# A change to a kernel

A Trainium2 kernel in raw Bass. Each change is traced through the code before it is run; then its result is given, and at the end why.

## The inputs

From the reference program:

~~~python
D_MODEL = 1024
BATCH = 1
SEQ = 512
DEPTH = 1
HEAD_DIM = 128
N_HEADS = D_MODEL // HEAD_DIM
GDN_HEADS = N_HEADS // 2
NSA_HEADS = N_HEADS - GDN_HEADS
GDN_WIDTH = GDN_HEADS * HEAD_DIM
NSA_WIDTH = NSA_HEADS * HEAD_DIM
GDN_CONV = 4
GDN_CHUNK = 64
CMP_BLOCK = 32
CMP_STRIDE = 16
SEL_BLOCK = 64
N_SELECT = 16
WINDOW = 512
Q_BLOCK = 128
D_FF = 2816
FFN_CONV = 3
N_GATES = 3
IN_SPLITS = (GDN_WIDTH, GDN_WIDTH, GDN_WIDTH, GDN_WIDTH, GDN_HEADS, GDN_HEADS,
             NSA_WIDTH, HEAD_DIM, HEAD_DIM, HEAD_DIM, HEAD_DIM, HEAD_DIM, HEAD_DIM,
             N_GATES * NSA_HEADS)
N_IN = 4 * GDN_WIDTH + 2 * GDN_HEADS + NSA_WIDTH + 6 * HEAD_DIM + N_GATES * NSA_HEADS
EPS = 1e-6
NEG_INF = -1e30
FORCE_BONUS = 1e4
POOL_WIDTH = D_MODEL // 2
POOL_GROUPS = 4
POOL_GROUP_WIDTH = POOL_WIDTH // POOL_GROUPS
POOL_WINDOWS = (2, 4, 8, 16)
CONV_WIDTH = D_MODEL // 2
CONV_KERNEL = 31
N_BRANCHES = 2
IN_WIDTH = POOL_WIDTH + 2 * CONV_WIDTH + N_BRANCHES * D_MODEL
def setup_inputs(seed=0):
    out = dict(first_inputs(seed))
    for name, value in second_inputs(seed + 1).items():
        if name != "x":
            out[name + "_2"] = value
    return out
def setup_inputs(seed=0):
    import zlib
    import numpy as np
    out = dict(_drawn_inputs(seed))
    spreads = {}
    factors = {'norm1_w': 8.0,
     'gdn_out_norm_w': 8.0,
     'nsa_q_norm_w': 8.0,
     'nsa_k_norm_cmp': 45.268,
     'nsa_k_norm_slc': 21.926,
     'nsa_k_norm_win': 8.0,
     'cmp_k_pos': 45.818,
     'cmp_k_w1': 2.761,
     'cmp_k_w2': 2.863,
     'cmp_v_pos': 64.0,
     'norm2_w': 7.225,
     'ffn_conv_b': 7.922,
     'ada_b_2': 5.859,
     'norm1_g_2': 5.164,
     'b_in_2': 64.0,
     'pool_scale_2': 20.548,
     'dw_bias_2': 64.0,
     'conv_ln_g_2': 58.104,
     'conv_ln_b_2': 200.0,
     'norm2_g_2': 32.64}
    for name, (base, spread) in spreads.items():
        noise = np.random.default_rng([zlib.crc32(name.encode()), seed]).standard_normal(out[name].shape)
        drawn = base * np.exp(spread * noise) if base else spread * noise
        out[name] = __import__('jax').numpy.asarray(drawn.astype(out[name].dtype))
    for name, factor in factors.items():
        out[name] = (out[name] * factor).astype(out[name].dtype)
    return out
~~~

## The kernel

This version passes the check below. Parts that the changes do not touch are left out, as marked.

~~~python
import numpy as np
import concourse.bass as bass
from concourse import mybir
from contextlib import ExitStack
F32 = mybir.dt.float32
U32 = mybir.dt.uint32
ALU = mybir.AluOpType
ACT = mybir.ActivationFunctionType
X = mybir.AxisListType.X
P = 128
S = 512
D = 1024
KT = D // P
NC = S // P
# ... lines 15 to 19 left out
NCMP = (S - 32) // 16 + 1
CMP_L, CMP_STRIDE = 32, 16
FF = 2816
FT = FF // P
SLOTS = 4
WIDE = FF // 2
LEVELS = 7
MANY = 14
# ... lines 28 to 35 left out
SB = TOPK // BATCH
HF = S // 2
TILE = HEADS * SB
def _cols(widths):
    out, at = {}, 0
    for name, w in widths:
        out[name] = (at, at + w)
# ... lines 43 to 50 stand in the diff
    ("kn_cmp", 1), ("kn_slc", 1), ("kn_win", 1), ("pos_k", CMP_L), ("pos_v", CMP_L), ("fconv", 2 * FT * 3),
    ("fbias", 2 * FT), ("b_in", 28), ("pscale", 4), ("dw", 4 * TAPS), ("dwb", 4), ("lng", 4), ("lnb", 4)])
# ... lines 53 to 58 stand in the diff
    FIRST[_n] = _at
    _at += _b
SLOTS2 = 3
EARLY = 8
CHUNK = 8
CHUNKS = -(-FT // CHUNK)
def ffn_at(i):
# ... lines 66 to 89 left out
def weight_order():
    order = [("w_in_2", 0, m) for m in range(28)] + [("branch", 0, m) for m in range(KT)]
    order += [("w_out_2", 0, m) for m in range(KT)] + [("query", 0, m) for m in range(EARLY)]
    for p in range(NC * TILE):
        order += [("query", 0, m) for m, q in QUERY_AT[0].items() if q == p]
        order += [("up", 1, b) for b, q in enumerate(UP_AT) if q == p]
        order += [("down", 1, d) for d, q in enumerate(DOWN_AT) if q == p]
# ... lines 97 to 114 left out
        self.at = dict(self.n)
# ... lines 116 to 123 left out
def build(nc, a, out):
    ctx = ExitStack()
    with ctx:
# ... lines 127 to 131 left out
        ring = sb("ring", [P, SLOTS, WIDE])
        const = sb("const", [P, NCONST])
        param = sb("param", [P, NPARAM])
# ... lines 135 to 139 left out
        silc = sb("silc", [P, 2, KT])
        AR = 33328
        arena = sb("arena", [P, AR])
        def area(at, *dims):
            n = int(np.prod(dims))
            assert at + n <= AR, (at, n)
            v = arena[:, at:at + n]
            names = "abcde"[:len(dims)]
            if len(dims) == 1:
                return v
            return v.rearrange("p (" + " ".join(names) + ") -> p " + " ".join(names),
                               **dict(zip(names[1:], dims[1:])))
        def cst(name):
            return const[:, CONST[name][0]:CONST[name][1]]
        def par(name, i=0, n=1):
            b = PARAM[name][0] + i
            return param[:, b:b + n]
        def mat(name):
            return mats[:, MATS[name][0]:MATS[name][1]]
# ... lines 159 to 164 stand in the diff
        kswn = area(11264, 2, S)
        vrow = area(12288, NC, 2, HD)
        roww = area(13312, KT, NROW)
        cv = area(15520, 2, S)
        small = area(16544, NC, 20)
        sgm = area(16624, NC, 16)
        gsm = area(16688, 8, 16)
# ... lines 172 to 195 left out
        kcp = area(0, 2, CMP_L, NCMP)
        hid = area(19008, 2, NCMP)
        hidT = area(20320, 2, P)
        rsB = t2[:, 0, :]
        kct = area(19072, NCMP)
# ... lines 201 to 210 left out
        acc_2 = area(FT * S + 3072, 12, S)
        ring_2 = area(FT * S + 9216, SLOTS, 2 * S)
# ... lines 213 to 215 left out
        w2 = wring[:, 0:SLOTS2 * D].rearrange("p (j n) -> p j n", n=D)
# ... lines 217 to 261 left out
        dead = CONST["upper"][0]
        diag = const[:, dead:dead + NB * BATCH * P].rearrange("p (b k n) -> p b k n", b=NB, k=BATCH)
# ... lines 264 to 267 left out
        PS = ctx.enter_context(nc.psum_tensor("PS", [P, 8, S], F32))
# ... lines 269 to 280 left out
        ada_2_used = sem("ada_2_used")
# ... lines 282 to 286 left out
        ada_used = sem("ada_used")
# ... lines 288 to 326 left out
        inputs_loaded = sem("inputs_loaded")
        rest_loaded = sem("rest_loaded")
# ... lines 329 to 342 left out
        modcol_done = sem("modcol_done")
# ... lines 344 to 350 left out
        params_loaded = sem("params_loaded")
# ... lines 352 to 378 left out
        silu_c_ready = sem("silu_c_ready")
# ... lines 380 to 404 left out
        slot_ready = [sem(f"slot{j}_ready") for j in range(SLOTS)]
        slot_a_ready = [sem(f"ada_slot{j}_ready") for j in range(SLOTS)]
        slot_2_ready = [sem(f"ada_2_slot{j}_ready") for j in range(SLOTS)]
        row_landed = [sem(f"expert_row{j}_ready") for j in range(RING)]
        def evicted(t):
# ... lines 410 to 417 left out
                return fy_ready, 2 * FT + m + 1
            if name == "down":
                return x2_ready, KT + m + 1
            return q_ready, 16 * half + m + 1
        def bank(name, half, m):
            return 2 + TURN[name, half, m] % SLOTS2
        block = ctx.enter_context(nc.Block())
# ... lines 425 to 437 stand in the diff
                with sp.Fori(lo, blocks // SLOTS) as i:
                    for j in range(SLOTS):
                        sp.wait_ge(blocks_done, FIRST[name] + i * SLOTS + j - SLOTS + 1)
                        if name == "down":
                            src = a[name][bass.ds(i * 2 + j // 2, 1)].rearrange("o p n -> p (o n)")[:, (j % 2) * WIDE:(j % 2 + 1) * WIDE]
                        else:
                            src = a[name][bass.ds(i * SLOTS + j, 1)].rearrange("o p n -> p (o n)")
                        sp.dma_start(ring[:, j, :width], src).then_inc(slot_ready[j], 16)
            for t, (name, half, m) in enumerate(ORDER):
                if (name, half, m) == ("query", 1, KT):
                    sp.wait_ge(fin_ready, 1)
                    sp.dma_start(out[0], prow).then_inc(out_done, 16)
                if t < SLOTS2:
                    sp.wait_ge(blocks_done, FIRST["down"] + 13 + t)
                else:
                    sp.wait_ge(half_done, t - SLOTS2 + 1)
                if name == "down":
                    c, k = divmod(m, KT)
                    lo, hi = c * CHUNK * P, min(FT, (c + 1) * CHUNK) * P
                    sp.dma_start(w2[:, t % SLOTS2, 0:hi - lo], a[name][k][:, lo:hi]).then_inc(slot_ready[t % SLOTS2], 16)
                else:
                    sp.dma_start(w2[:, t % SLOTS2, :], a[name][m]).then_inc(slot_ready[t % SLOTS2], 16)
            for c in range(1, NC - 1):
                sp.wait_ge(fin_ready, c + 1)
                sp.dma_start(out[c], prow).then_inc(out_done, 16)
            for v in range(2):
                sp.wait_ge(fin_ready, NC + 1 + v)
                sp.dma_start(out[NC - 1][:, v * S:(v + 1) * S], prow[:, v * S:(v + 1) * S]).then_inc(out_done, 16)
            sp.wait_ge(out_done, 16 * (NC + 1))
        @block.tensor
        def _(pe):
            def mm(o, l, r, start=True, stop=True):
                return nc.tensor.matmul(o, l, r, start=start, stop=stop)
            def tiles(j, n=KT):
                return [ring[:, j, k * P:(k + 1) * P] for k in range(n)]
            def gemm(name, rhs, freed, base, first=0, last=None, h=None, n=S):
                last = dict((n, b) for n, b, _ in STREAM)[name] if last is None else last
                with pe.Fori(first // SLOTS, last // SLOTS) as i:
                    for j in range(SLOTS):
                        pe.wait_ge(slot_ready[j], 16 * (FIRST[name] // SLOTS) + 16 + i * 16)
                        pe.wait_ge(freed, base + i * SLOTS + j - 3)
                        for k, w in enumerate(tiles(j)):
                            if j == 0 and h is not None:
                                pe.wait_ge(h_ready, KT * h + k + 1)
                            ins = mm(PS[:, j, :n], w, rhs[:, k, :], k == 0, k == KT - 1)
                        ins.then_inc(blocks_done, 1)
            def norm(n, w=S):
                for k in range(KT):
                    pe.wait_ge(sq_ready, KT * n + k + 1)
                    mm(PS[:, 7, :w], ones, sq[:, k % 2, :w], k == 0, k == KT - 1).then_inc(sq_used, 1)
            def columns(src, blk, g):
# ... lines 489 to 497 stand in the diff
            for c in range(NC):
                for k in range(KT):
                    if c == 0:
# ... lines 501 to 506 stand in the diff
                mm(PS[0:MANY, b, :], cst("strip")[:, MANY - 1 - row:2 * MANY - 1 - row], sq[:, t % 2, :], t == first, t == final
                   ).then_inc(hm_used, 1)
            def spread(i, row, src, b, freed):
                pe.wait_ge(hm_normed, freed)
                mm(PS[:, b, :], ident[0:MANY, row:row + 1].to_broadcast([MANY, P]), src).then_inc(hm_bc, 1)
            def gate_sums():
                pe.wait_ge(g_ready, 1)
                mm(PS[:, 4, 0:16], cst("upper"), gsm[:, 5, :])
                mm(PS[:, 4, 16:32], ones, gsm[:, 5, :]).then_inc(gc_done, 1)
            def decay(h):
# ... lines 517 to 524 left out
                mm(PS[:, 2, :], ones, Ug[:, h, :, :].rearrange("p c n -> p (c n)"))
                mm(PS[:, 3, :], ones, Ib[:, h, :, :].rearrange("p c n -> p (c n)"))
# ... lines 527 to 533 left out
            def turn(i):
# ... lines 535 to 538 left out
                else:
                    pe.wait_ge(kv_done, i - 1)
                for c in range(NC):
                    t = slice(c * P, (c + 1) * P)
                    ins = nc.tensor.transpose(PS[:, 6 + i % 2, t], qkv[:, 8 + i if i < 4 else i, t], ident)
                ins.then_inc(tr_ready, 1)
            pe.wait_ge(row_evac, 2 * NC)
            for m in range(24):
                j = m % SLOTS
                b = j if m < 12 else m % 2
                pe.wait_ge(slot_ready[j], 16 * (m // SLOTS + 1))
                if m >= 14:
                    pe.wait_ge(zq_ready, m - 13)
                elif m >= 4:
                    pe.wait_ge(conv_ready, m - 3)
                for k, w in enumerate(tiles(j)):
                    ins = mm(PS[:, b, :], w, hT[:, k, :], k == 0, k == KT - 1)
# ... lines 556 to 566 stand in the diff
                if 2 <= m < 10:
                    many_sum(m - 2, 0, 7, 7)
                if 11 <= m < 19:
                    i = m - 11
                    if i == 0:
                        pe.wait_ge(hm_recip, 1)
                    spread(i, i // 2 + 4 * (i % 2), rs[0:MANY, 0, :], 7, i)
                if m in (13, 15, 17, 19):
                    decay((m - 13) // 2)
                if m >= 19:
                    for i in ((0,), (1, 2), (3, 4), (5, 6), (7,))[m - 19]:
                        turn(i)
            pe.wait_ge(zq_ready, 12)
            for h in range(NH):
                pe.wait_ge(am_ready, h + 1)
                for c in range(NC):
                    ins = nc.tensor.transpose(PS[:, h, c * P:(c + 1) * P], Am[:, h, c, :], ident)
# ... lines 584 to 599 left out
            with pe.Fori(0, LEVELS - 2) as i:
# ... lines 601 to 605 left out
            for h in range(NH):
                level(LEVELS - 1, h)
                if h:
                    second(LEVELS - 2, h - 1, True)
            second(LEVELS - 2, NH - 1, True)
            pe.wait_ge(tt_ready, NH * LEVELS)
# ... lines 612 to 620 left out
                ins.then_inc(uw_done, 1)
            pe.wait_ge(u_ready, NH)
            pe.wait_ge(w_ready, NH)
            def spread_b(i):
                if i == 0:
                    pe.wait_ge(hm_recip, 2)
                spread(8 + i, 8 + i, rsB[0:MANY, :], 6 + i % 2, 8 + max(0, i - 1))
            def compress(z):
                for b in range(4):
                    j = b
                    pe.wait_ge(slot_ready[j], 16 * (FIRST["cmp"] // SLOTS + z + 1))
                    for k in range(KT):
                        n = b * KT + k
                        ins = mm(PS[:NCMP, z, :P], kcp[:, z, n, :], ring[:, j, k * P:(k + 1) * P], n == 0, n == CMP_L - 1)
                    ins.then_inc(blocks_done, 1)
            for c in range(NC):
                t = slice(c * P, (c + 1) * P)
                pe.wait_ge(state_ready, NH * c + 1)
                for h in range(NH):
                    hh = slice(h * P, (h + 1) * P)
                    ins = mm(PS[:, 0, hh], wT[:, h, c, :], Sst[:, h, :])
# ... lines 642 to 665 left out
            for h in range(NH):
                many_sum(MANY + h, MANY, MANY + 3, 5)
# ... lines 668 to 670 left out
            compress(0)
            pe.wait_ge(hm_recip, 3)
            for h in range(NH):
                spread(MANY + h, 8 + h, rs[0:MANY, 0, :], 6 + h % 2, 13 + h)
            compress(1)
            for z in range(2):
                pe.wait_ge(hid_ready, z + 1)
                ins = nc.tensor.transpose(PS[:, 2 + z, :NCMP], hidT[:NCMP, z, :], ident[:NCMP, :NCMP])
            ins.then_inc(hid_turned, 1)
            pe.wait_ge(hid_ready, 4)
            pe.wait_ge(rest_loaded, 16)
            mm(PS[:, 0, :NCMP], mat("w2k"), hid[:, 0, :])
            mm(PS[:NCMP, 1, :HD], hid[:, 1, :], mat("w2v")).then_inc(kc_done, 1)
            pe.wait_ge(hs_ready, 1)
            mm(PS[:, 4, :NCMP], ones, sq[:, 0, :NCMP]).then_inc(hs_used, 1)
            pe.wait_ge(hs_normed, 1)
            pe.wait_ge(vc_ready, 1)
            def scores(n):
                c, h = divmod(n, NH)
                if n >= 1:
                    pe.wait_ge(sc_ready, n)
# ... lines 692 to 697 left out
                mm(PS[:, 4, :NCMP], q, kct[:, :NCMP]).then_inc(sc_done, 1)
            scores(0)
            scores(1)
            for n in range(NC * NH):
# ... lines 702 to 707 left out
                for k in range(c + 1):
                    nc.tensor.transpose(PS[:, 6, k * P:(k + 1) * P], Pm[:, n % 2, 0, k * P:(k + 1) * P], ident)
                for k in range(c + 1):
                    nc.tensor.transpose(PS[:, 7, k * P:(k + 1) * P], Pm[:, n % 2, 1, k * P:(k + 1) * P], ident)
                nc.tensor.transpose(PS[:NCMP, 5, P:2 * P], Pc[:, n % 2, :NCMP], ident
# ... lines 713 to 721 left out
                mm(o, vcr[:NCMP, :], PT[:NCMP, n % 2, 8, :], False, True).then_inc(av_done, 1)
# ... lines 723 to 728 left out
            pe.wait_ge(ff_ready, FT)
            for m in range(KT):
                if m == 1:
                    pe.wait_ge(ada_2_used, 4 * SLOTS)
                    for g in range(4):
                        columns(acc_2, 1, g)
                if m >= 4:
                    pe.wait_ge(x2_ready, m - 3)
                for u in range(2):
                    q = 2 * m + u
                    pe.wait_ge(slot_ready[q % SLOTS], 16 * ((FIRST["down"] + q) // SLOTS + 1))
                    for k in range(FT // 2):
                        kk = u * (FT // 2) + k
                        ins = mm(PS[:, m % 4, :HF], ring[:, q % SLOTS, k * P:(k + 1) * P], gT[:, kk, :], kk == 0, kk == FT - 1)
                    ins.then_inc(blocks_done, 1)
            norm(2, HF)
            pe.wait_ge(ada_2_used, 8 * SLOTS)
            pe.wait_ge(mod_ready, 3)
            for g in range(4, 8):
                columns(acc_2, 1, g)
            def weights(name, s, m):
                t = TURN[name, s, m]
                pe.wait_ge(slot_ready[t % SLOTS2], 16 * (FIRST["down"] // SLOTS + 4 + t // SLOTS2 + 1))
                if t >= SLOTS2:
                    pe.wait_ge(*evicted(t - SLOTS2))
                return [w2[:, t % SLOTS2, k * P:(k + 1) * P] for k in range(KT)]
            def expand(m):
                w = weights("up", 1, m)
                if m == 0:
                    pe.wait_ge(h_ready, KT * 3)
                for k in range(KT):
                    ins = mm(PS[:, bank("up", 1, m), :HF + 2], w[k], hf[:, k, :], k == 0, k == KT - 1)
                ins.then_inc(half_done, 1)
            def contract(c, m):
                w = weights("down", 1, c * KT + m)
# ... lines 764 to 766 left out
                for k in range(tiles_):
                    ins = mm(PS[:, bank("down", 1, c * KT + m), :HF], w[k], gc[:, c % 2, k, :], k == 0, k == tiles_ - 1)
                ins.then_inc(half_done, 1)
            def project(s, m):
                for k, w in enumerate(weights("w_in_2", s, m)):
# ... lines 772 to 782 left out
            def ln_mean(s):
                pe.wait_ge(dw_done, s + 1)
                pe.wait_ge(pscaled, 4 * s + 4)
                for g in range(4):
                    ins = mm(PS[:, 5, :HF], ones, yc[s][:, g, :], g == 0, g == 3)
                ins.then_inc(ln_sum1, 1)
            def ln_var(s):
                pe.wait_ge(ln_mu, s + 1)
                for g in range(4):
                    pe.wait_ge(ln_sq, 4 * s + g + 1)
                    ins = mm(PS[:, 5, :HF], ones, sq4[:, g, :], g == 0, g == 3)
                ins.then_inc(ln_sum2, 1)
            def branches(s, m):
                w = weights("branch", s, m)
# ... lines 797 to 805 left out
            def project_out(s, m):
                w = weights("w_out_2", s, m)
# ... lines 808 to 812 left out
            def square_sum(s, k):
# ... lines 814 to 818 left out
                mm(PS[:, 5, :HF], ones, sq4[:, k % 4, :], k == 0, k == KT - 1).then_inc(sq3_used, 1)
            def query(s, m):
                w = weights("query", s, m)
# ... lines 822 to 834 left out
            def turn_rows(c, half, b):
                for k in range(4):
                    ins = nc.tensor.transpose(PS[:, b, k * P:(k + 1) * P],
                                              hv[:, c // 2, 4 * half + k, (c % 2) * P:(c % 2 + 1) * P], ident)
# ... lines 839 to 857 left out
            def side_sum(c):
                pe.wait_ge(side_used, sides(TILE * (c + 1)))
                for v in range(2):
                    mm(PS[:, v, :], ident, side[:, v * S:(v + 1) * S], False, False)
            def broadcast_row(i):
                pe.wait_ge(hr_ready, 4)
                pe.wait_ge(brow_ready, i)
                for k in range(4):
                    n_ = 4 * (i % 2) + k
                    col = mod[:, 1, 40 + n_:41 + n_] if i < 2 else par("final", n_)
                    ins = mm(PS[:, 7, k * P:(k + 1) * P], col.to_broadcast([P, P]), ident)
                ins.then_inc(brow_done, 1)
            def turn_x(c, v):
# ... lines 871 to 873 left out
                for k in range(4):
                    ins = nc.tensor.transpose(PS[:, 7, k * P:(k + 1) * P], xT[:, 4 * v + k, c * P:(c + 1) * P], ident)
# ... lines 876 to 882 left out
            pe.wait_ge(ada_2_used, 12 * SLOTS)
            for g in range(8, 12):
                columns(acc_2, 1, g)
# ... lines 886 to 904 left out
            def beside(p):
# ... lines 906 to 944 left out
                if p in BROW_AT:
                    broadcast_row(BROW_AT.index(p))
# ... lines 947 to 961 left out
        def _(act):
            n = Count()
            A = nc.scalar.activation
            act.wait_ge(params_loaded, 16)
            A(silc[:, 0, :], par("c", 0, KT), ACT.Silu).then_inc(silu_c_ready, 1)
            act.wait_ge(silu_c_ready, n(silu_c_ready))
            A(silc[:, 1, :], par("c_2", 0, KT), ACT.Silu).then_inc(silu_c_ready, 1)
            act.wait_ge(silu_c_ready, n(silu_c_ready))
            def norm(z, col, shift, final=None, base=0, w=S, parts=None, done=0):
# ... lines 971 to 977 left out
                act.wait_ge(sq_used, KT * (z + 1))
                A(rs[:, 0, :w], PS[:, 7, :w], ACT.Sqrt, bias=eps, scale=1.0 / D).then_inc(std_ready, 1)
                act.wait_ge(std_ready, n(std_ready))
                act.wait_ge(mod_ready, min(z + 1, 3))
                for q, part in enumerate([hT] if parts is None else parts):
                    for k in range(KT):
                        act.wait_ge(normed, KT * (done + q) + k + 1)
                        h = part[:, k, :]
                        A(h, h, ACT.Identity, bias=shift(k), scale=eff[:, col, k:k + 1]).then_inc(h_ready, 1)
                        act.wait_ge(h_ready, n(h_ready))
            act.wait_ge(inputs_loaded, 32)
            norm(0, 0, lambda k: mod[:, 0, k:k + 1])
            for c in range(NC):
                act.wait_ge(rows_done, c + 1)
                A(vrow[:, c, :, :].rearrange("p z d -> p (z d)"), PS[:, c, :2 * HD], ACT.Copy).then_inc(row_evac, 1)
                act.wait_ge(row_evac, n(row_evac))
                A(small[:, c, :], PS[:, c, 2 * HD:NROW], ACT.Copy).then_inc(row_evac, 1)
                act.wait_ge(row_evac, n(row_evac))
            A(sgm, small[:, :, NH:], ACT.Sigmoid).then_inc(gate_sg, 1)
            act.wait_ge(gate_nz, 1)
            A(gsm[:, 2, :], gsm[:, 1, :], ACT.Exp).then_inc(gate_e, 1)
            act.wait_ge(gate_e, n(gate_e))
            A(gsm[:, 3, :], gsm[:, 2, :], ACT.Ln, bias=one).then_inc(gate_ln, 1)
# ... lines 1001 to 1005 left out
            def root_many(many, dst, b):
                act.wait_ge(hm_used, many)
                A(dst, PS[0:MANY, b, :], ACT.Sqrt, bias=eps[0:MANY], scale=cst("hscale")[0:MANY]).then_inc(hm_std, 1)
            for m in range(12):
# ... lines 1010 to 1017 left out
                if m == 9:
                    root_many(8, rs[0:MANY, 0, :], 7)
# ... lines 1020 to 1026 left out
            for m in range(12, 24):
                act.wait_ge(blocks_done, FIRST["w_in"] + m + 1)
                dst = mix[:, m - 12, :] if m < 20 else (kcvc[:, m - 20, :] if m < 22 else kswn[:, m - 22, :])
                A(dst, PS[:, m % 2, :], ACT.Silu if m < 16 else ACT.Copy).then_inc(zq_ready, 1)
# ... lines 1031 to 1039 left out
            with act.Fori(0, LEVELS - 2) as i:
# ... lines 1041 to 1043 left out
                n.leave(LEVELS - 2)
            for h in range(NH):
                keep_y(LEVELS - 2, h)
# ... lines 1047 to 1050 left out
            for c in range(NC):
# ... lines 1052 to 1054 left out
                if c == 2:
                    root_many(MANY, rsB[0:MANY, :], 5)
# ... lines 1057 to 1059 left out
            for h in range(NH):
                square_many(MANY + h, oT[:, h, :])
            root_many(MANY + NH, rs[0:MANY, 0, :], 5)
            for z in range(2):
                act.wait_ge(blocks_done, FIRST["cmp"] + 4 * (z + 1))
                A(hidT[:NCMP, z, :], PS[:NCMP, z, :P], ACT.Silu).then_inc(hid_ready, 1)
                act.wait_ge(hid_ready, n(hid_ready))
            act.wait_ge(hid_turned, 1)
            for z in range(2):
                A(hid[:, z, :], PS[:, 2 + z, :NCMP], ACT.Copy).then_inc(hid_ready, 1)
            act.wait_ge(kc_done, 1)
            A(kct[:, :NCMP], PS[:, 0, :NCMP], ACT.Copy).then_inc(kc_ready, 1)
            act.wait_ge(kc_ready, n(kc_ready))
            A(vcr[:NCMP, :], PS[:NCMP, 1, :HD], ACT.Copy).then_inc(vc_ready, 1)
            act.wait_ge(hm_used, MANY + NH)
            A(sq[:, 0, :NCMP], kct[:, :NCMP], ACT.Square).then_inc(hs_ready, 1)
            act.wait_ge(hs_used, 1)
            A(rs[:, 1, :NCMP], PS[:, 4, :NCMP], ACT.Sqrt, bias=eps, scale=1.0 / HD).then_inc(hs_std, 1)
            def exps(t):
# ... lines 1079 to 1085 left out
                A(Pc[:, t % 2, :NCMP], sc[:, t % 2, :NCMP], ACT.Exp, scale=SCALE, accum_out=m[:, 6:7]).then_inc(p_ready, 1)
            exps(0)
            exps(1)
            for t in range(NC * NH):
# ... lines 1090 to 1095 left out
                A(PT[:NCMP, t % 2, 8, :], PS[:NCMP, 5, P:2 * P], ACT.Copy).then_inc(pt_act, 1)
# ... lines 1097 to 1140 left out
            def ln_root(s):
                act.wait_ge(ln_sum2, s + 1)
                A(rs3, PS[:, 5, :HF], ACT.Sqrt, bias=eps, scale=1.0 / S).then_inc(ln_std, 1)
# ... lines 1144 to 1160 left out
            def root3(s):
                act.wait_ge(sq3_used, KT * (s + 1))
                A(rs3, PS[:, 5, :HF], ACT.Sqrt, bias=eps, scale=1.0 / D).then_inc(std3_ready, 1)
# ... lines 1164 to 1214 left out
            def weigh_row(p, r, k, done):
# ... lines 1216 to 1218 left out
                A(diag[:, b, k, :], ident, ACT.Copy, scale=wts[:, b, k:k + 1]).then_inc(done, 1)
# ... lines 1220 to 1226 left out
            def weigh_pair(p, r):
# ... lines 1228 to 1237 left out
                if p in SIDE:
                    A(diag[:, b, 0, :], ident, ACT.Copy, scale=wts[:, b, 0:1]).then_inc(diag_ready, 1)
                else:
                    A(diag[:, b, 0, :], ident, ACT.Copy, scale=wts[:, b, 0:1]).then_inc(act_step, 1)
                    act.wait_ge(w_ready2, BATCH * p + 2)
                    A(diag[:, b, 1, :], ident, ACT.Copy, scale=wts[:, b, 1:2]).then_inc(diag_ready, 1)
# ... lines 1244 to 1259 left out
            def deviation(c):
                act.wait_ge(fin_sq, c + 1)
                A(fin[:, 0:1], fin[:, 0:1], ACT.Sqrt, bias=eps, scale=1.0 / D).then_inc(fin_std, 1)
            def beside(p):
# ... lines 1264 to 1305 left out
                if p - 2 in BROW_AT:
                    keep_brow(BROW_AT.index(p - 2))
# ... lines 1308 to 1325 left out
            A(fin[:, 3:4], eps, ACT.Sqrt).then_inc(act_step, 1)
# ... lines 1327 to 1333 left out
        def _(dve):
# ... lines 1335 to 1351 left out
                return v.rearrange("p c n -> p (c n)")
            MUL, ADD, SUB, MAX, MIN = ALU.mult, ALU.add, ALU.subtract, ALU.max, ALU.min
            def modulation(blk, lo, hi):
                dve.wait_ge(modcol_done, 12 * blk + hi // 4)
                tt(mod[:, blk, lo:hi], PS[:, 6, 48 * blk + lo:48 * blk + hi], par("ada_b" if blk == 0 else "ada_b_2", lo, hi - lo), ADD).then_inc(vec_step, 1)
                dve.wait_ge(vec_step, n(vec_step))
                for u, g in enumerate(("norm1", "norm2") if blk == 0 else ("norm1_2", "norm2_2")):
# ... lines 1359 to 1369 stand in the diff
                        ts(dst, w, c_, None, MUL, ALU.bypass).then_inc(vec_step, 1)
                    else:
                        stt(dst, w, c_, dst, MUL, ADD).then_inc(used if u else vec_step, 1)
                    dve.wait_ge(used if u else vec_step, n(used if u else vec_step))
            def norm(t, parts=((hT, 0, S, 0),)):
                dve.wait_ge(std_ready, t + 1)
                for h, lo, hi, fresh in parts:
                    r = rs[:, 0, max(lo, fresh):hi]
                    V.reciprocal(r, r).then_inc(vec_step, 1)
                    dve.wait_ge(vec_step, n(vec_step))
                    for k in range(KT):
                        tt(h[:, k, :], xT[:, k, lo:hi], rs[:, 0, lo:hi], MUL).then_inc(normed, 1)
                        dve.wait_ge(normed, n(normed))
            dve.wait_ge(silu_c_ready, 2)
            for g in range(3):
# ... lines 1385 to 1391 stand in the diff
                if m >= 2:
                    dve.wait_ge(qkv_ready, m - 1)
                o, y = cv[:, m % 2, :], PS[:, m % SLOTS, :]
                ts(o, y, par("gconv", 4 * m + 3), None, MUL, ALU.bypass).then_inc(vec_step, 1)
                dve.wait_ge(vec_step, n(vec_step))
                for t in (1, 2):
                    stt(o[:, t:], y[:, :S - t], par("gconv", 4 * m + 3 - t), o[:, t:], MUL, ADD).then_inc(vec_step, 1)
# ... lines 1399 to 1420 left out
            upper, strict = cst("upper"), cst("strict")
# ... lines 1422 to 1426 left out
            def decay_masks():
                dve.wait_ge(g_ready, 1)
                for h in range(NH):
                    tt(Ug[:, h], mid(upper, NC), last(gsm[:, 5, h::NH], P), MUL).then_inc(ug_ready if h == NH - 1 else vec_step, 1)
                    dve.wait_ge(ug_ready if h == NH - 1 else vec_step, n(ug_ready if h == NH - 1 else vec_step))
            def beta_masks():
                for h in range(NH):
                    tt(Ib[:, h], mid(ident, NC), last(beta[:, :, h], P), MUL).then_inc(ug_ready if h == NH - 1 else vec_step, 1)
# ... lines 1435 to 1438 left out
            def scale_many(i, dst, gain, b):
                dve.wait_ge(hm_bc, i + 1)
                stt(dst, dst, gain, PS[:, b, :], MUL, MUL).then_inc(hm_normed, 1)
# ... lines 1442 to 1444 left out
            def decay(h):
# ... lines 1446 to 1452 left out
                tt(m3, PS[:, 3, :].rearrange("p (c n) -> p c n", n=P), mid(strict, NC), MUL).then_inc(vec_step, 1)
# ... lines 1454 to 1457 left out
                dve.wait_ge(dec_exp, h + 1)
                tt(d3, d3, mid(upper, NC), MUL).then_inc(vec_step, 1)
                dve.wait_ge(vec_step, n(vec_step))
                tt(flat(attnT[:, h]), PS[:, 5, :], d, MUL).then_inc(vec_step, 1)
                dve.wait_ge(vec_step, n(vec_step))
                tt(d, PS[:, 4, :], d, MUL).then_inc(vec_step, 1)
                dve.wait_ge(vec_step, n(vec_step))
# ... lines 1465 to 1477 stand in the diff
                    gate_prefix()
                if m == 6:
                    key_gain()
                if m == 8:
                    decay_masks()
                if m == 9:
                    beta_masks()
                if m == 10:
                    inverse_many(1, rs[0:MANY, 0, :])
# ... lines 1487 to 1511 left out
            def level(h, lv):
                b = CONST["levels"][0]
                mask = const[:, b:b + P] if isinstance(lv, int) and lv == 0 else const[:, bass.ds(lv * P + b, P)]
# ... lines 1515 to 1523 left out
            for h in range(NH):
                level(h, 0)
                tt(TT[:, h], mid(ident, NC), Am[:, h], SUB).then_inc(vec_step, 1)
                dve.wait_ge(vec_step, n(vec_step))
            for h in range(NH):
                dve.wait_ge(tr_ready, 8 + h + 1)
                tt(Tm[:, h], mid(ident, NC), PS[:, h, :].rearrange("p (c n) -> p c n", n=P), SUB).then_inc(tt_ready, 1)
                dve.wait_ge(tt_ready, n(tt_ready))
                level(h, 1)
            with dve.Fori(0, LEVELS - 2) as i:
# ... lines 1534 to 1537 left out
                n.leave(LEVELS - 2)
            for h in range(NH):
                dve.wait_ge(pq_done, (LEVELS - 2) * NH + h + 1)
# ... lines 1541 to 1546 left out
            def windows(z):
                k_ = kcvc[:, z, :]
                win = bass.AP(k_.tensor, k_.offset, [list(k_.ap[0]), [1, CMP_L], [CMP_STRIDE, NCMP]])
                tt(kcp[:, z], win, last(par("pos_k" if z == 0 else "pos_v", 0, CMP_L), NCMP), ADD).then_inc(kcp_ready, 1)
            def scale_b(i):
                dst = mix[:, 4 + i, :] if i < 4 else kswn[:, i - 4, :]
                scale_many(8 + i, dst, par("qnorm") if i < 4 else par("kn_slc" if i == 4 else "kn_win"), 6 + i % 2)
            dve.wait_ge(state_ready, n(state_ready))
            dve.wait_ge(zq_ready, 10)
            for c in range(NC):
# ... lines 1557 to 1563 left out
                if c == 2:
                    inverse_many(2, rsB[0:MANY, :])
# ... lines 1566 to 1574 left out
            inverse_many(3, rs[0:MANY, 0, :])
            for h in range(NH):
                scale_many(MANY + h, oT[:, h, :], par("onorm"), 6 + h % 2)
                dve.wait_ge(hm_normed, MANY + h + 1)
# ... lines 1579 to 1582 left out
            V.reciprocal(rs[:, 1, :NCMP], rs[:, 1, :NCMP]).then_inc(vec_step, 1)
            dve.wait_ge(vec_step, n(vec_step))
            stt(kct[:, :NCMP], kct[:, :NCMP], par("kn_cmp"), rs[:, 1, :NCMP], MUL, MUL).then_inc(hs_normed, 1)
            dve.wait_ge(hs_normed, n(hs_normed))
            cneg = cst("cmpneg").rearrange("p (c n) -> p c n", n=NCMP)
            cmask = cst("cmpmask").rearrange("p (c n) -> p c n", n=NCMP)
            def prep(t):
# ... lines 1590 to 1594 left out
                tt(both[:, :, c * P:], both[:, :, c * P:], mid(cst("causal"), 2), ADD).then_inc(vec_step, 1)
                masked = n(vec_step)
                tt(sc[:, t % 2, :NCMP], PS[:, 4, :NCMP], cneg[:, c, :], ADD).then_inc(sc_ready, 1)
# ... lines 1598 to 1601 left out
                V.tensor_reduce(m[:, 0:1], sc[:, t % 2, :NCMP], X, MAX).then_inc(vec_step, 1)
# ... lines 1603 to 1605 left out
                ts(sc[:, t % 2, :NCMP], sc[:, t % 2, :NCMP], m[:, 0:1], None, SUB, ALU.bypass).then_inc(sc_sub, 1)
            def normalise(t):
# ... lines 1608 to 1615 left out
                stt(Pc[:, t % 2, :NCMP], Pc[:, t % 2, :NCMP], m[:, 12:13], cmask[:, c, :], MUL, MUL).then_inc(pn_ready, 1)
# ... lines 1617 to 1631 left out
            def residual(name, blk, col, ready, blocks=1, w=S):
                for m in range(KT):
                    dve.wait_ge(blocks_done, FIRST[name] + blocks * (m + 1))
                    stt(xT[:, m, :w], PS[:, m % 4, :w], mod[:, blk, col + m:col + m + 1], xT[:, m, :w], MUL, ADD).then_inc(ready, 1)
                    dve.wait_ge(ready, n(ready))
            residual("w_out", 0, 16, x1_ready)
            norm(1, ((hv[:, 0], 0, HF, 0), (hf, HF - 2, S, HF)))
# ... lines 1639 to 1645 stand in the diff
                    for z in range(2):
                        j = 2 * u + z
                        f = 4 * i + j
                        dve.wait_ge(blocks_done, FIRST["up"] + f + 1)
                        o = (y0 if z == 0 else y1)[:, u, :]
                        ts(o, PS[:, j, :HF], par("fconv", 3 * f + 2), par("fbias", f), MUL, ADD).then_inc(vec_step, 1)
                        dve.wait_ge(vec_step, n(vec_step))
# ... lines 1653 to 1658 left out
            for m in range(KT):
                ada_steps(44 + 13 * m // 2, 44 + 13 * (m + 1) // 2)
                dve.wait_ge(blocks_done, FIRST["down"] + 2 * (m + 1))
# ... lines 1662 to 1677 left out
            cnt = cst("poolcnt").rearrange("p (g n) -> p g n", n=16)
            def pool_diff(s, g):
# ... lines 1680 to 1689 left out
                for s_ in range(g + 1):
                    dst = (cs1, cs2)[s_ % 2]
                    d_ = 1 << s_
                    lo = 2 * d_ - 1
                    tt(dst[:, lo:], src[:, lo:], src[:, lo - d_:16 + HF - d_], ADD).then_inc(vec_step, 1)
                    dve.wait_ge(vec_step, n(vec_step))
                    src = dst
# ... lines 1697 to 1780 left out
            def gate_value(t):
# ... lines 1782 to 1786 left out
                if c == 2 and k == 0:
                    dve.wait_ge(half_done, TURN["down", 1, KT - 1] + 1)
                tt(gc[:, c % 2, k, :], o, yv[:, t % 2, :], MUL).then_inc(ff_ready, 1)
                dve.wait_ge(ff_ready, n(ff_ready))
            def add_part(m):
                dve.wait_ge(half_done, TURN["down", 1, m] + 1)
                k = m % KT
                o = xT[:, k, HF:]
                stt(o, PS[:, bank("down", 1, m), :HF], gate_f[:, k:k + 1], o, MUL, ADD).then_inc(x2_ready, 1)
# ... lines 1796 to 1811 left out
            iota = cst("iota")
# ... lines 1813 to 1817 left out
            def route(r, j):
# ... lines 1819 to 1865 left out
                elif j == 12:
# ... lines 1867 to 1869 left out
                    tt(eqv, last(ifl, 16), mid(iota, 2, 16), ALU.is_equal).then_inc(vec_step, 1)
# ... lines 1871 to 1928 left out
            def finish_last():
# ... lines 1930 to 1940 left out
                ts(fin[:, 2:3], fin[:, 0:1], 1.0 / D, eps, MUL, ADD).then_inc(fin_ready, 1)
# ... lines 1942 to 2006 left out
                    if j == 3 and r + 1 < STEPS:
                        gate_scale(r + 1)
                    if r + 2 < STEPS:
                        route(r + 2, j)
                    if j % BATCH == BATCH - 1:
                        beside(r * SB + j // BATCH)
# ... lines 2013 to 2022 stand in the diff
            with pool.Fori(1, 12) as i:
                for j in range(SLOTS):
                    pool.wait_ge(ada_2_used, i * SLOTS + j - SLOTS + 1)
                    pool.dma_start(ring_2[:, j, :],
                                   a["ada_2"][bass.ds(i * SLOTS + j, 1)].rearrange("o p n -> p (o n)")
                                   ).then_inc(slot_2_ready[j], 16)
# ... lines 2029 to 2049 left out
def constants():
# ... lines 2051 to 2054 left out
    put("ident", np.eye(P))
    put("ones", np.ones((P, P)))
    put("upper", i[:, None] <= i[None, :])
    put("strict", i[:, None] < i[None, :])
    put("causal", np.where(i[None, :] <= i[:, None], 0.0, NEG))
    lv = []
    for l in range(LEVELS):
# ... lines 2062 to 2064 left out
    put("levels", np.stack(lv, 1))
    t = np.arange(NC)[None, :, None] * P + i[:, None, None]
    seen = np.arange(NCMP)[None, None, :] * CMP_STRIDE + CMP_L - 1 <= t
    put("cmpneg", np.where(seen, 0.0, NEG))
    put("cmpmask", seen)
    cnt = np.stack([1.0 / np.minimum(np.arange(1, 17), w) for w in PW])
    put("poolcnt", np.broadcast_to(cnt[None], (P, 4, 16)))
    put("iota", np.broadcast_to(np.arange(16.0), (P, 16)))
    strip = np.zeros((P, 2 * MANY - 1))
    strip[:, MANY - 1] = 1.0
    put("strip", strip)
    put("hscale", np.where(i < 8, 1.0, 1.0 / HD))
    put("eps", np.full((P, 1), EPS))
    put("one", np.ones((P, 1)))
    return c
def layout(i):
    g = {k: np.asarray(v) for k, v in i.items()}
    a = {"const": constants()}
# ... lines 2083 to 2085 left out
    at = np.cumsum([0, W4, W4, W4, W4, NH, NH, W4] + [HD] * 6 + [3 * NH])
# ... lines 2087 to 2090 left out
    a["ada"], a["ada_2"] = rows_of(g["ada_w"][0]), rows_of(g["ada_w_2"][0])
    a["cmp"] = np.ascontiguousarray(np.stack([g["cmp_k_w1"][0], g["cmp_v_w1"][0]])
# ... lines 2093 to 2097 left out
    a["down"] = tiles_of(g["ffn_w_down"][0])
# ... lines 2099 to 2127 left out
    a["param"] = p
# ... lines 2129 to 2142 left out
~~~

## The check

Each version is built for the chip and then run in the instruction-level simulator with its race detector on. The run must end, and the outputs must be finite and agree with the reference within bounds. A version can fail by a data race, a semaphore race, a deadlock, NaN or inf, wrong values, a read of memory that it has not written, or a refusal by the build. The simulator fills memory that was never written with NaN and refuses most reads of bytes that still belong to an earlier tile. The race detector takes semaphore waits and drains, with what follows from them, as order. Queue order serves between TensorE's matmuls and transposes, except in the row-tile case below; on another engine it does not order a compute instruction's write after an earlier compute instruction's read, whatever the distance. It also counts as data races, when nothing orders them, two engines on one PSUM bank and 32-partition quadrant, reads included; two matmuls from different row tiles of one tiling mode into one bank and quadrant; and two Pool instructions in which different Q7 cores both read or both write the same 16 partitions, the cores being counted from each operand's start partition. A wait on an engine's compute instruction covers its earlier compute instructions. Most reads of SBUF or PSUM bytes last written under another tensor's name are refused, padding included.

## Change 1, to the kernel above

~~~diff
--- before.py
+++ after.py
@@ -43,8 +43,8 @@
         at += w
     return out, at
 CONST, NCONST = _cols([
-    ("ident", P), ("ones", P), ("upper", P), ("strict", P), ("causal", P), ("levels", LEVELS * P),
-    ("cmpneg", NC * NCMP), ("cmpmask", NC * NCMP), ("poolcnt", 4 * 16), ("iota", 16), ("strip", 2 * MANY - 1), ("hscale", 1), ("eps", 1), ("one", 1)])
+    ("ones", P), ("eps", 1), ("one", 1), ("ident", P), ("upper", P), ("strict", P), ("causal", P), ("levels", LEVELS * P),
+    ("cmpneg", NC * NCMP), ("cmpmask", NC * NCMP), ("poolcnt", 4 * 16), ("iota", 16), ("strip", 2 * MANY - 1), ("hscale", 1)])
 PARAM, NPARAM = _cols([
     ("c", KT), ("c_2", KT), ("ada_b", 48), ("ada_b_2", 48), ("norm1", KT), ("norm2", KT), ("norm1_2", KT),
     ("norm2_2", KT), ("final", KT), ("gconv", 12 * 4), ("a_log", 16), ("dt", 16), ("onorm", 1), ("qnorm", 1),
@@ -53,6 +53,8 @@
 MATS, NMATS = _cols([("w2k", P), ("w2v", P), ("keys1", P), ("keys2", P), ("poolw", 4 * P)])
 STREAM = [("w_in", 24, D), ("cmp", 8, D), ("w_out", 8, D), ("up", 2 * FT, D),
           ("down", 16, WIDE)]
+ON_TENSOR = 3
+RING_GROUPS = [g for g in range(12) if g != ON_TENSOR]
 FIRST = {}
 _at = 0
 for _n, _b, _w in STREAM:
@@ -159,6 +161,7 @@
         ident, ones, eps, one = cst("ident"), cst("ones"), cst("eps"), cst("one")
         acc = area(19008, 12, S)
         ring_a = area(26944, SLOTS, 2 * S)
+        ada_t = area(0, SLOTS, 2 * S)
         qkv = area(0, 12, S)
         mix = area(6144, 8, S)
         kcvc = area(10240, 2, S)
@@ -425,13 +428,17 @@
         @block.sync
         def _(sp):
             first = STREAM[0]
-            sp.dma_start(param[:], a["param"]).then_inc(params_loaded, 16)
+            sp.dma_start(param[:, 0:2 * KT], a["param"][:, 0:2 * KT]).then_inc(params_loaded, 16)
+            for j in range(SLOTS):
+                sp.dma_start(ada_t[:, j, :], a["ada"][ON_TENSOR * SLOTS + j]).then_inc(slot_2_ready[j], 16)
+            sp.dma_start(const[:, 0:P + 2], a["const"][:, 0:P + 2]).then_inc(inputs_loaded, 16)
             sp.dma_start(xT[:], a["x"]).then_inc(inputs_loaded, 16)
-            sp.dma_start(const[:], a["const"]).then_inc(inputs_loaded, 16)
+            sp.dma_start(param[:, 2 * KT:], a["param"][:, 2 * KT:]).then_inc(params_loaded, 16)
             sp.wait_ge(ada_used, 2 * SLOTS)
             sp.dma_start(roww, a["roww"]).then_inc(rows_loaded, 16)
             for j in range(SLOTS):
                 sp.dma_start(ring[:, j, :D], a["w_in"][j]).then_inc(slot_ready[j], 16)
+            sp.dma_start(const[:, P + 2:], a["const"][:, P + 2:]).then_inc(inputs_loaded, 16)
             sp.dma_start(mats[:], a["mats"]).then_inc(rest_loaded, 16)
             for name, blocks, width in STREAM:
                 lo = 1 if name == first[0] else 0
@@ -489,9 +496,18 @@
                 for q in range(4):
                     ins = mm(PS[:, 6, 48 * blk + 4 * g + q:48 * blk + 4 * g + q + 1], src[:, g, q * P:(q + 1) * P], ones[:, 0:1])
                 ins.then_inc(modcol_done, 1)
+            pe.wait_ge(silu_c_ready, 1)
+            for k in range(KT):
+                if k % 2 == 0:
+                    pe.wait_ge(slot_2_ready[k // 2], 16)
+                for q in range(4):
+                    at = 4 * ON_TENSOR + q
+                    ins = mm(PS[:, 6, at:at + 1], ada_t[:, k // 2, (k % 2) * S + q * P:(k % 2) * S + (q + 1) * P],
+                             silc[:, 0, k:k + 1], k == 0 and q == 0, k == KT - 1 and q == 3)
+            ins.then_inc(modcol_done, 1)
             pe.wait_ge(inputs_loaded, 32)
             norm(0)
-            for g in range(4):
+            for g in range(ON_TENSOR):
                 pe.wait_ge(ada_used, SLOTS * (g + 1))
                 columns(acc, 0, g)
             pe.wait_ge(rows_loaded, 16)
@@ -501,6 +517,7 @@
                         pe.wait_ge(h_ready, k + 1)
                     ins = mm(PS[:, c, :NROW], hT[:, k, c * P:(c + 1) * P], roww[:, k, :], k == 0, k == KT - 1)
                 ins.then_inc(rows_done, 1)
+            pe.wait_ge(inputs_loaded, 48)
             def many_sum(t, first, final, b):
                 pe.wait_ge(hm_ready, t + 1)
                 row = t if t < MANY else t - 6
@@ -556,11 +573,11 @@
                 ins.then_inc(blocks_done, 1)
                 if m == 2:
                     for g in range(4, 8):
-                        pe.wait_ge(ada_used, SLOTS * (g + 1))
+                        pe.wait_ge(ada_used, SLOTS * g)
                         columns(acc, 0, g)
                 if m in (3, 5, 7, 9):
                     g = 8 + (m - 3) // 2
-                    pe.wait_ge(ada_used, SLOTS * (g + 1))
+                    pe.wait_ge(ada_used, SLOTS * g)
                     columns(acc, 0, g)
                 if m == 3:
                     gate_sums()
@@ -1359,11 +1376,11 @@
                     if lo <= 8 + 24 * u < hi:
                         stt(eff[:, 2 * blk + u, :], mod[:, blk, 8 + 24 * u:16 + 24 * u], 1.0, par(g, 0, KT), ADD, MUL).then_inc(mod_ready, 1)
                         dve.wait_ge(mod_ready, n(mod_ready))
-            def matvec(blk, g, weights, landed, used, dst, k0=0, k1=KT):
+            def matvec(blk, turn, weights, landed, used, dst, k0=0, k1=KT):
                 for k in range(k0, k1):
                     j, u = divmod(k, 2)
                     if u == 0:
-                        dve.wait_ge(landed[j], g * 16 + 16)
+                        dve.wait_ge(landed[j], turn * 16 + 16)
                     w = weights[:, j, u * S:(u + 1) * S]
                     c_ = silc[:, blk, k:k + 1]
                     if k == 0:
@@ -1385,7 +1402,7 @@
                 matvec(0, g, ring_a, slot_a_ready, ada_used, acc[:, g, :])
             dve.wait_ge(inputs_loaded, 32)
             norm(0)
-            matvec(0, 3, ring_a, slot_a_ready, ada_used, acc[:, 3, :])
+            dve.wait_ge(params_loaded, 32)
             modulation(0, 0, 16)
             def conv(m):
                 dve.wait_ge(blocks_done, m + 1)
@@ -1465,13 +1482,14 @@
                 tt(flat(At[:, h]), d, m, MUL).then_inc(prep_done, 1)
                 dve.wait_ge(prep_done, n(prep_done))
             for g in range(4, 8):
-                matvec(0, g, ring_a, slot_a_ready, ada_used, acc[:, g, :])
+                matvec(0, RING_GROUPS.index(g), ring_a, slot_a_ready, ada_used, acc[:, g, :])
+            dve.wait_ge(inputs_loaded, 48)
             gate_logits()
             for m in range(12):
                 conv(m)
                 if m < 8:
                     g = 8 + m // 2
-                    matvec(0, g, ring_a, slot_a_ready, ada_used, acc[:, g, :], 4 * (m % 2), 4 * (m % 2) + 4)
+                    matvec(0, RING_GROUPS.index(g), ring_a, slot_a_ready, ada_used, acc[:, g, :], 4 * (m % 2), 4 * (m % 2) + 4)
                 if m == 1:
                     gate_decay()
                 if m == 4:
@@ -1639,7 +1657,7 @@
             def ada_steps(lo, hi):
                 for q in range(lo, hi):
                     g, k = divmod(q, KT)
-                    matvec(1, g, ring_2, slot_2_ready, ada_2_used, acc_2[:, g, :], k, k + 1)
+                    matvec(1, g + 1, ring_2, slot_2_ready, ada_2_used, acc_2[:, g, :], k, k + 1)
             for i in range(FT // 2):
                 ada_steps(4 * i, 4 * i + 4)
                 for u in range(2):
@@ -2013,10 +2031,11 @@
             finish_last()
         @block.gpsimd
         def _(pool):
-            for t in range(12 * SLOTS):
+            for t in range(len(RING_GROUPS) * SLOTS):
                 if t >= SLOTS:
                     pool.wait_ge(ada_used, t - SLOTS + 1)
-                pool.dma_start(ring_a[:, t % SLOTS, :], a["ada"][t]).then_inc(slot_a_ready[t % SLOTS], 16)
+                block_ = RING_GROUPS[t // SLOTS] * SLOTS + t % SLOTS
+                pool.dma_start(ring_a[:, t % SLOTS, :], a["ada"][block_]).then_inc(slot_a_ready[t % SLOTS], 16)
             pool.wait_ge(att_ready, NC * NH)
             for j in range(SLOTS):
                 pool.dma_start(ring_2[:, j, :], a["ada_2"][j]).then_inc(slot_2_ready[j], 16)
~~~

### Trace

1. Hunks in diff order.
- Column tables: `const` now begins `ones`, `eps`, `one`, then `ident` and the rest.
- `ON_TENSOR = 3`, and `RING_GROUPS` with 11 groups.
- `ada_t = area(0, SLOTS, 2 * S)`, arena columns 0 to 4095.
- SP queue: `param` split at column 16 (both halves on `params_loaded`), four `ada_t` loads on `slot_2_ready[j]`, `const` split at column 130 (both halves on `inputs_loaded`, the second after the `ada_used` wait).
- PE: group 3 computed by matmuls into `PS[:, 6, 12:16]`, with one `modcol_done` increment; the column loop runs g = 0..2; a wait `inputs_loaded` 48 after the row products; later `ada_used` waits become `SLOTS * g`.
- DVE: `matvec` takes a turn number; group 3 is dropped; waits `params_loaded` 32 and `inputs_loaded` 48 appear; `ada_2` turns move by one.
- Pool: 44 loads instead of 48.

2. Column reorder. `cst` goes by name, and `put` in `constants` is also called by name; its body is among the left-out lines. The head 0:130 holds `ones` 0..127, `eps` 128 and `one` 129. `diag` starts at `CONST["upper"][0]`, now 258 instead of 256. It still covers `upper` and what follows, with `ones`, `ident`, `eps` and `one` mostly before it; `eps` and `one` have moved out of the tail. `hscale`, `strip` and `iota` remain at the end, two columns earlier overall relative to the new total, while `diag` moves two columns later relative to the start. Could `diag` reach `poolcnt` or `iota`? The sections from `upper` to the end used to contain `eps` and `one` last; those from `upper` to `iota` are unchanged in length and order, so offsets relative to `upper` are the same. The overlap is unchanged.

3. `ada_t` memory. It spans 0..4095 and shares bytes with `qkv` (0..6143). `acc` is 19008..25151, `ring_a` 26944..31039, `roww` 13312..15519. The first later writer of `qkv` follows `conv(m)`, which waits `blocks_done`, incremented by PE instructions behind the `ada_t` matmuls in program order. Matmuls complete in order, so the earlier reads are over. The arena is one tensor name, so the naming rule is not involved.

4. The new matmuls. For k = 0, 2, 4, 6 PE waits `slot_2_ready[0..3]` at 16, then reads `ada_t[:, k // 2, (k % 2) * S + ...]`. The stationary operand is [128,128], the moving one `silc[:, 0, k:k + 1]` [128,1], the output [128,1] at column 12 + q. `pe.wait_ge(silu_c_ready, 1)` covers `silc[:, 0]`; ACT then writes `silc[:, 1]`, other bytes.
Are four interleaved groups in one bank right? Only k=0, q=0 has start. The PSUM page of the Trainium skill says that a first matmul clears bits over the whole bank and quadrants, and that a later one overwrites where the bit is clear. Thus q = 1..3 at k=0 overwrite, and k = 1..7 add. Later `columns` matmuls clear bits, not data, and these sums are already finished. Mathematically the sum over k and partitions equals the former DVE product plus the `ones` reduction.

5. `modcol_done`. It counts 1 after group 3, then 2, 3, 4 for g = 0, 1, 2. `modulation(0, 0, 16)` waits `hi // 4` = 4, which needs all four groups. Then 5..8 at m=2 and 9..12 at m = 3, 5, 7, 9, so block 1 still starts at 12. PE writes bank 6 again at m=2, after it has waited for `h_ready`, which depends on ACT's `mod_ready` wait, so after DVE's read of the first 16 columns.

6. Turn numbers. `RING_GROUPS` is 0,1,2,4,...,11. Group 4 is turn 3: DVE waits 3 * 16 + 16 = 64 on a slot, and Pool's loads t = 12..15 bring that count to 64. Its `block_` is 4 * 4 + j = 16 + j. After group 4 `ada_used` is 16, equal to `SLOTS * 4`. Group 8 is turn 7, giving 32 = `SLOTS * 8`; group 11 is turn 10, giving 44, with t = 40..43 the last loads.
`ada_2`: each `slot_2_ready[j]` starts at 16 from SP, and Pool's first load makes 32. DVE waits (0 + 1) * 16 + 16 = 32, and for g=11, 208 = 16 + 12 * 16. Pool issues after `att_ready`, far behind PE's waits at 16. These counts agree.

7. Late `const` and progress. SP's wait `ada_used` 8 is met by DVE groups 0 and 1, which need only `silu_c_ready` and Pool's loads. PE waits 48 before `strip`, `upper` and `ident`; DVE waits 48 before `gate_logits`; ACT's printed uses of the tail follow PE or DVE signals. No cycle appears. DVE's `norm(0)` reads no parameter, and `modulation` follows `params_loaded` 32.

8. Does `act.wait_ge(params_loaded, 16)` prove that the head of `param` has landed? SP issues
`sp.dma_start(param[:, 0:2 * KT], ...).then_inc(params_loaded, 16)`
and, with only other loads and no wait between them,
`sp.dma_start(param[:, 2 * KT:], ...).then_inc(params_loaded, 16)`.
The DMA page says that the engines finish independently, that completion is not FIFO per issuing engine, and that two DMAs in flight on one semaphore let a wait at 16 pass from partial increments of both. Nothing makes SP wait for the first before issuing the second. So 16 can be reached by increments from the second load while part of the head is absent, and ACT's `Silu` on `par("c", 0, KT)` would read it. Formerly there was a single increment of 16 on this semaphore, so the wait was unambiguous. This is a wait that different increments can meet.

9. Does `inputs_loaded` have the same fault? The waits at 32 by PE, ACT and DVE mean const head plus `xT`. The third load, `const[:, P + 2:]`, follows `sp.wait_ge(ada_used, 2 * SLOTS)`. DVE reaches 8 in its first two groups, before its own `dve.wait_ge(inputs_loaded, 32)`, so `ada_used` carries no evidence that the first two loads are complete. The third load's increments can therefore help reach 32 while `xT` is still landing. The fault occurs a second time.

10. Weighing. Arithmetic, PSUM bits, slot counts, buffer reuse and progress hold on the printed lines. Two semaphores now collect increments from several unordered DMAs while an intermediate value is waited for. The first met is `params_loaded` at 16, ACT's first instruction; `inputs_loaded` at 32 follows. The unread bytes are a consequence of the same fault, so the semaphore itself would be reported first. The forecast is a semaphore race; what could save it is a checker that orders DMAs of one issuing queue, which the stated rules do not offer.

Verdict before the run: it fails with a semaphore race (chance of passing: 25 in 100).

### Result

The version failed with a semaphore race.

~~~text
SemaphoreRace: SP (I-59) increments semaphore 180:params_loaded from 16 to 32 and is not ordered after Activation (I-5920)'s wait for it >= 16, which can be met by SP (I-52) (incremented it to 16) and also by this update: on hardware the wait may pass after either.
~~~

## Trying a fix

Step 8 found it: I-52 is the head of `param`, I-59 the rest, and Activation's I-5920 waits for 16 on `params_loaded`. Here the second increment is to be ordered after the first. Step 9's `inputs_loaded` at 32 needs the same; SP waits supply both.

~~~diff
--- before.py
+++ after.py
@@ -434,4 +434,5 @@
             sp.dma_start(const[:, 0:P + 2], a["const"][:, 0:P + 2]).then_inc(inputs_loaded, 16)
             sp.dma_start(xT[:], a["x"]).then_inc(inputs_loaded, 16)
+            sp.wait_ge(params_loaded, 16)
             sp.dma_start(param[:, 2 * KT:], a["param"][:, 2 * KT:]).then_inc(params_loaded, 16)
             sp.wait_ge(ada_used, 2 * SLOTS)
@@ -439,4 +440,5 @@
             for j in range(SLOTS):
                 sp.dma_start(ring[:, j, :D], a["w_in"][j]).then_inc(slot_ready[j], 16)
+            sp.wait_ge(inputs_loaded, 32)
             sp.dma_start(const[:, P + 2:], a["const"][:, P + 2:]).then_inc(inputs_loaded, 16)
             sp.dma_start(mats[:], a["mats"]).then_inc(rest_loaded, 16)
~~~

Each later increment now follows the complete increments that the earlier waits count, so it cannot help to meet them. SP waits only for loads it has already issued, so no cycle arises, and no semaphore or count is added. What remains is a fault the first one hid: a left-out reader of the late `const` columns, a left-out wait for the old `ada_used` total of 48, or the interleaved sums in bank 6. A pass is more likely. Chance of passing: 81 in 100.

The patched version stopped with an error in the simulator.

~~~text
RuntimeError: Attempt to update semaphore #242 ada_2_slot0_ready in software dma but it must start at 0 and instead its value is 16
~~~

### A second try, on top of the first

The first fault is gone, and another that it hid now shows. The message says that a software DMA updates semaphore 242, `ada_2_slot0_ready`, which must start at 0 but holds 16. That is `slot_2_ready[0]`: SP's `ada_t` load for j = 0 brought it to 16, then Pool's first `ring_2` load is the software DMA that updates it. Step 6 took 16 plus 16 as sound because the counts agree; the Trainium skill's DMA page asks for 0 at the first DMA use. The same holds for j = 1 to 3. The repair here gives SP's loads another semaphore and undoes `g + 1`. `rows_loaded` is printed only with SP's load of `roww`, so four `ada_t` loads make 64 and `roww` makes 80. SP waits for 64 before loading `roww`, so 64 stays unambiguous. A new semaphore might exceed the supply.

~~~diff
--- before.py
+++ after.py
@@ -431,5 +431,5 @@
             sp.dma_start(param[:, 0:2 * KT], a["param"][:, 0:2 * KT]).then_inc(params_loaded, 16)
             for j in range(SLOTS):
-                sp.dma_start(ada_t[:, j, :], a["ada"][ON_TENSOR * SLOTS + j]).then_inc(slot_2_ready[j], 16)
+                sp.dma_start(ada_t[:, j, :], a["ada"][ON_TENSOR * SLOTS + j]).then_inc(rows_loaded, 16)
             sp.dma_start(const[:, 0:P + 2], a["const"][:, 0:P + 2]).then_inc(inputs_loaded, 16)
             sp.dma_start(xT[:], a["x"]).then_inc(inputs_loaded, 16)
@@ -437,4 +437,5 @@
             sp.dma_start(param[:, 2 * KT:], a["param"][:, 2 * KT:]).then_inc(params_loaded, 16)
             sp.wait_ge(ada_used, 2 * SLOTS)
+            sp.wait_ge(rows_loaded, 16 * SLOTS)
             sp.dma_start(roww, a["roww"]).then_inc(rows_loaded, 16)
             for j in range(SLOTS):
@@ -500,7 +501,6 @@
                 ins.then_inc(modcol_done, 1)
             pe.wait_ge(silu_c_ready, 1)
+            pe.wait_ge(rows_loaded, 16 * SLOTS)
             for k in range(KT):
-                if k % 2 == 0:
-                    pe.wait_ge(slot_2_ready[k // 2], 16)
                 for q in range(4):
                     at = 4 * ON_TENSOR + q
@@ -513,5 +513,5 @@
                 pe.wait_ge(ada_used, SLOTS * (g + 1))
                 columns(acc, 0, g)
-            pe.wait_ge(rows_loaded, 16)
+            pe.wait_ge(rows_loaded, 16 * SLOTS + 16)
             for c in range(NC):
                 for k in range(KT):
@@ -1660,5 +1660,5 @@
                 for q in range(lo, hi):
                     g, k = divmod(q, KT)
-                    matvec(1, g + 1, ring_2, slot_2_ready, ada_2_used, acc_2[:, g, :], k, k + 1)
+                    matvec(1, g, ring_2, slot_2_ready, ada_2_used, acc_2[:, g, :], k, k + 1)
             for i in range(FT // 2):
                 ada_steps(4 * i, 4 * i + 4)
~~~

Only Pool's loads now update `slot_2_ready`, which starts at 0, and turn g again waits for 16 * g + 16. PE waits for 64 before reading any `ada_t` slot and for 80 before `roww`; the fifth load is ordered after the first four. The tensor group now starts only when all four blocks are in. A left-out wait on `rows_loaded` would break the count. The run got as far as Pool's later loads, which favours a pass. Chance of passing: 88 in 100.

The patched version passed the check.

The run confirms that the build, the race detector and the values accept the patched version; it was not run on a chip. The patch cures both reported faults and keeps group 3 on PE. It gives up an overlap: PE waits for all four `ada_t` blocks, where `slot_2_ready[k // 2]` let it begin after the first. The wait for 32 on `inputs_loaded` was never tested alone. That a new semaphore "might exceed the supply" was a guess. The second try says that `rows_loaded` is printed only with SP's load of `roww`; PE's wait for 16 on it is printed too, and the try raises that wait to 80. The first try's list of what remained did not include the fault on `slot_2_ready`.

## Why change 1 failed

The deciding rule for the first fault is the DMA page's, as in step 8; the checker adds that, for DMA loads on one semaphore, an increment outside a `>=` wait's count must be ordered after the wait or after the increments it counted. Before the change one whole-`param` load made the only increment, so ACT's wait asked for the full total.

The runs showed a second fault. A semaphore that a software DMA updates must hold 0 at the first such update. That rule comes from the simulator's refusal, and the DMA page of the Trainium skill asks for the same: one dedicated semaphore, 0 at first DMA use. Before the change Pool's loads were the first to raise `slot_2_ready[j]`. Shifting DVE's turn by one keeps the waits consistent but cannot meet a rule about the starting value.

A chip can be harmed by the first fault: 16 may arrive with part of the head still unlanded, and `Silu` would read stale `c`. The page reports stale partitions of this kind on trn2; this kernel was not run there.

The trace in hindsight. Step 8 decided the first result. Step 6 missed the second fault: its arithmetic is right, but "These counts agree" is not enough for a semaphore that a software DMA must find at 0, and step 10 carried the omission on.

One side remark in step 2 is false: "`hscale`, `strip` and `iota` remain at the end, two columns earlier overall". `upper` goes from 256 to 258 and `iota`, `strip` and `hscale` shift two columns later with it; `hscale` sits third from the end before and last after. The overlap conclusion stands.

Step 9's fault, `inputs_loaded` at 32 with a third load to come, was not reported by a run, because the first try mended it together with the other. The code supports it, and in the patched version SP waits for 32 before loading the `const` tail.

Step 3 on writers of `qkv` and step 7 on ACT's uses rest partly on left-out lines. The patched version's pass agrees with both, and with step 4's sums in bank 6.

To carry over. When one DMA is split in two on the same semaphore, check every wait below the new total: unless the issuer is ordered, before starting the second load, after that wait or after the increments it counts, either load's increments can meet it. When a load borrows a semaphore, check also that no software DMA needs to find it at 0.
